# A change to a kernel

A Trainium2 kernel in raw Bass. Each change is traced through the code before it is run; then its result is given, and at the end why.

## The inputs

From the reference program:

~~~python
D_MODEL = 1024
BATCH = 1
SEQ = 256
DEPTH = 2
N_MIXERS = 2
N_RG_LAYERS = (DEPTH + 1) // 2
N_AT_LAYERS = DEPTH // 2
NORM_EPS = 1e-6
LRU_WIDTH = D_MODEL
LRU_N_BLOCKS = 4
LRU_BLOCK_W = LRU_WIDTH // LRU_N_BLOCKS
CONV_WIDTH = 4
LRU_C = 8.0
A_MIN, A_MAX = 0.9, 0.999
ATT_WIDTH = D_MODEL
N_HEADS = 8
HEAD_DIM = ATT_WIDTH // N_HEADS
ROT_DIM = HEAD_DIM // 4
ROPE_THETA = 500000.0
MOBA_BLOCK = 256
MOBA_TOPK = 3
Q_CHUNK = 16
kernel_name = "hybrid_rglru_moba_gated"
_drawn_inputs = setup_inputs
def setup_inputs(seed: int = 0) -> dict:
    key = jax.random.key(seed)
    ks = jax.random.split(key, 20)
    na, nb = N_RG_LAYERS, N_AT_LAYERS
    f32 = jnp.float32
    def nrm(k, shape, fan_in):
        return jax.random.normal(k, shape, f32) * (fan_in ** -0.5)
    a_c = jax.random.uniform(ks[9], (na, LRU_WIDTH), f32, A_MIN, A_MAX)
    a0 = a_c ** (1.0 / LRU_C)
    lam = jnp.log(a0) - jnp.log1p(-a0)
    return {
        "x": jax.random.normal(ks[0], (BATCH, SEQ, D_MODEL), f32),
        "rg_norm": 1.0 + 0.02 * jax.random.normal(ks[1], (na, D_MODEL), f32),
        "rg_w_in": nrm(ks[2], (na, D_MODEL, 2 * LRU_WIDTH), D_MODEL),
        "rg_conv_w": nrm(ks[3], (na, CONV_WIDTH, LRU_WIDTH), CONV_WIDTH),
        "rg_conv_b": 0.01 * jax.random.normal(ks[4], (na, LRU_WIDTH), f32),
        "rg_w_rgate": nrm(ks[5], (na, LRU_N_BLOCKS, LRU_BLOCK_W, LRU_BLOCK_W), LRU_BLOCK_W),
        "rg_b_rgate": 0.01 * jax.random.normal(ks[6], (na, LRU_N_BLOCKS, LRU_BLOCK_W), f32),
        "rg_w_igate": nrm(ks[7], (na, LRU_N_BLOCKS, LRU_BLOCK_W, LRU_BLOCK_W), LRU_BLOCK_W),
        "rg_b_igate": 0.01 * jax.random.normal(ks[8], (na, LRU_N_BLOCKS, LRU_BLOCK_W), f32),
        "rg_lambda": lam,
        "rg_w_out": nrm(ks[10], (na, LRU_WIDTH, D_MODEL), LRU_WIDTH),
        "at_norm": 1.0 + 0.02 * jax.random.normal(ks[11], (nb, D_MODEL), f32),
        "at_w_in": nrm(ks[12], (nb, D_MODEL, 4 * ATT_WIDTH), D_MODEL),
        "at_w_out": nrm(ks[13], (nb, ATT_WIDTH, D_MODEL), ATT_WIDTH),
        "final_norm": 1.0 + 0.02 * jax.random.normal(ks[14], (D_MODEL,), f32),
    }
def setup_inputs(seed=0):
    import zlib
    import numpy as np
    out = dict(_drawn_inputs(seed))
    spreads = {}
    factors = {'rg_norm': 6.063,
     'rg_b_rgate': 8.0,
     'rg_b_igate': 8.0,
     'at_norm': 8.0,
     'final_norm': 2.879}
    for name, (base, spread) in spreads.items():
        noise = np.random.default_rng([zlib.crc32(name.encode()), seed]).standard_normal(out[name].shape)
        drawn = base * np.exp(spread * noise) if base else spread * noise
        out[name] = __import__('jax').numpy.asarray(drawn.astype(out[name].dtype))
    for name, factor in factors.items():
        out[name] = (out[name] * factor).astype(out[name].dtype)
    return out
~~~

## The kernel

This version passes the check below. Parts that the changes do not touch are left out, as marked.

~~~python
from contextlib import ExitStack
import numpy as np
import concourse.bass as bass
from concourse import mybir
from concourse.alu_op_type import AluOpType as ALU
D = 1024
T = 256
P = 128
KT = D // P
WARM = 20
NPIECE = 4
TT = T // P
NR = 4
CW = D // NR
HT = CW // P
TAPS = 4
ROT = 32
HALF = ROT // 2
EPS = 1e-6
SCALE = float(P) ** -0.5
NTERM = 8
NCONST = TAPS + 4
CHUNK = KT * CW
GCHUNK = HT * 2 * CW
S_XQ, S_GK, S_RV, S_OG, S_O2 = range(5)
NSLOT = 5
F32, F32R, BF16 = mybir.dt.float32, mybir.dt.float32r, mybir.dt.bfloat16
ACT = mybir.ActivationFunctionType
AX = mybir.AxisListType.X
def build(nc, x_t, w_xq, w_gk, w_ri, w_v, w_og, w_o2, consts, tables, out_t):
    ctx = ExitStack()
    with ctx:
        def sb(name, cols, dt=F32):
            return ctx.enter_context(nc.sbuf_tensor(name, [P, cols], dt))
        def sem(name):
            return ctx.enter_context(nc.semaphore(name))
        raw = [sb(f"raw{j}", CHUNK) for j in range(NSLOT)]
        whi = [sb(f"whi{j}", CHUNK, F32R) for j in range(NSLOT)]
        wlo = [sb(f"wlo{j}", CHUNK, F32R) for j in range(NSLOT)]
        xt = sb("xt", KT * T)
        hhi, hlo = sb("hhi", KT * T, F32R), sb("hlo", KT * T, F32R)
        sq = sb("sq", KT * T)
        cg = sb("cg", (NCONST + 3) * KT)
        tab = sb("tab", 2 * P + 2 * TT * HALF)
        ones = sb("ones", P)
        ssum = sb("ssum", T)
        ssum2 = sb("ssum2", T)
        xn, gs = sb("xn", HT * T), sb("gs", HT * T)
        zeros = sb("zeros", 2 * T, BF16)
        warm = sb("warm", 1)
# ... lines 51 to 61 left out
        tr, ti, tg = sb("tr", HT * T), sb("ti", HT * T), sb("tg", HT * T)
        av, a2 = sb("av", HT * T), sb("a2", HT * T)
        mv, ix = sb("mv", HT * T), sb("ix", HT * T)
        uu, hh = sb("uu", HT * T), sb("hh", HT * T)
        sg, yy = sb("sg", HT * T), sb("yy", HT * T)
        yhi, ylo = sb("yhi", HT * T, F32R), sb("ylo", HT * T, F32R)
        qk = sb("qk", TT * 4 * P)
        rt, vv = mv, ix
        qT, kT = tr, ti
        pr = sb("pr", HT * 3 * P)
        pT = sb("pT", HT * 3 * P)
        mx, nb, rs, rc = (sb(n, HT * TT) for n in ("mx", "nb", "rs", "rc"))
        def psum(name):
            return ctx.enter_context(nc.psum_tensor(name, [P, 2 * T], F32))
        W = [psum(f"work{i}") for i in range(4)]
        A = [psum(f"acc{i}") for i in range(4)]
        def v3(t, n, m, at=0):
            return t[:, at:at + n * m].rearrange("p (n m) -> p n m", n=n)
        def f(t):
            return t.bitcast(F32)
        con, gn = cg[:, 0:NCONST * KT], cg[:, NCONST * KT:]
        idm, rp = tab[:, 0:2 * P], tab[:, 2 * P:]
        g_rg, g_at, g_fin = (gn[:, i * KT:(i + 1) * KT] for i in range(3))
        cos_t, sin_t = (rp[:, i * TT * HALF:(i + 1) * TT * HALF] for i in range(2))
        ident, mask = idm[:, 0:P], idm[:, P:2 * P]
        sums_before = (0, KT // 2 - 1, KT // 2 - 1 + KT - 1, KT - 2 + KT - 1)
        raw_in = [sem(f"raw_in{j}") for j in range(NSLOT)]
        x_in = [sem(f"x_in{c}") for c in range(NPIECE)]
        w0_in = [sem(f"w0_in{c}") for c in range(2)]
        hi_rdy = [sem(f"hi_rdy{j}") for j in range(NSLOT)]
        lo_rdy = [sem(f"lo_rdy{j}") for j in range(NSLOT)]
        used = [sem(f"used{j}") for j in range(NSLOT)]
        (c_in, i_in, half_hi, half_lo, diag_rdy, rb_done, rb_rdy, const_rdy, sq_rdy, ss_done, std_rdy, h_hi, h_lo, c4_rdy, ssum_step, gn_rdy, xn_rdy, lam_abs, lam_step, hb_rdy, e_lam,
         zero_done, con_v_rdy, cb_v_rdy, i_done, out_done, xc_init, conv_step, xchi_rdy,
         xclo_rdy, tr_rdy, ti_rdy, tg_rdy, a_rdy, a2_rdy, a2c_rdy, m_rdy, ix_rdy, u_rdy, scan_rdy, sg_rdy, y_rdy,
         yhi_rdy, ylo_rdy, x1_rdy, rtok_rdy, q_rdy, k_rdy, v_rdy, rope_m, rope_rdy, t_done,
         qT_rdy, kT_rdy, s_done, masked, mx_rdy, nb_rdy, exp_rdy, rc_rdy, pr_rdy, pT_done, pT_a,
         pT_v, o_done, out_w, out_rdy, xg_rdy, ssum2_step, pool_out, pool_waited, tg1_rdy) = (sem(n) for n in (
             "c_in i_in half_hi half_lo diag_rdy rb_done rb_rdy const_rdy sq_rdy ss_done std_rdy h_hi h_lo c4_rdy ssum_step gn_rdy xn_rdy lam_abs lam_step hb_rdy e_lam "
             "zero_done con_v_rdy cb_v_rdy i_done out_done xc_init conv_step xchi_rdy "
             "xclo_rdy tr_rdy ti_rdy tg_rdy a_rdy a2_rdy a2c_rdy m_rdy ix_rdy u_rdy scan_rdy sg_rdy y_rdy "
             "yhi_rdy ylo_rdy x1_rdy rtok_rdy q_rdy k_rdy v_rdy rope_m rope_rdy t_done "
             "qT_rdy kT_rdy s_done masked mx_rdy nb_rdy exp_rdy rc_rdy pr_rdy pT_done pT_a "
             "pT_v o_done out_w out_rdy xg_rdy ssum2_step pool_out pool_waited tg1_rdy").split())
        block = ctx.enter_context(nc.Block())
        @block.sync
        def _(sp):
            def load(j, n, dram, at, words=CHUNK, first=False):
                if not first:
                    sp.wait_ge(hi_rdy[j], n)
                    sp.wait_ge(lo_rdy[j], n)
                sp.dma_start(raw[j][:, 0:words],
                             dram[bass.ds(at, 1), :, :].rearrange("a p c -> p (a c)")).then_inc(raw_in[j], 16)
            for c in range(NPIECE):
                w = slice(c * KT * T // NPIECE, (c + 1) * KT * T // NPIECE)
# ... lines 117 to 121 left out
            load(S_RV, 0, w_ri, 0, GCHUNK, first=True)
            sp.dma_start(tab[:, :], tables).then_inc(i_in, 16)
            load(S_XQ, 1, w_xq, 1)
            load(S_GK, 1, w_gk, 1)
# ... lines 126 to 153 left out
        @block.gpsimd
        def _(pool):
            pool.memset(zeros[:, :], 0.0).then_inc(const_rdy, 1)
            pool.memset(ones[:, :], 1.0).then_inc(const_rdy, 1)
            pool.memset(eps[:, :], EPS).then_inc(const_rdy, 1)
            pool.memset(minus1[:, :], -1.0).then_inc(const_rdy, 1)
            ts, tt = pool.tensor_scalar, pool.tensor_tensor
            pool.wait_ge(c_in, 16)
            L8 = NR * HT
            con3 = v3(con, L8, NCONST)
            lam_in = con3[:, :, NCONST - 1]
            L = [lam[:, i * L8:(i + 1) * L8] for i in range(6)]
            steps = 0
            def chain(ins):
                nonlocal steps
                steps += 1
                ins.then_inc(lam_step, 1)
                pool.wait_ge(lam_step, steps)
            ts(v3(half_b, L8, 2), con3[:, :, TAPS + 1:TAPS + 3], 0.5, None, ALU.mult).then_inc(hb_rdy, 1)
            chain(ts(L[5], lam_in, 0.0, None, ALU.min))
            chain(ts(L[2], lam_in, 0.0, None, ALU.max))
            tt(L[0], L[5], L[2], ALU.subtract).then_inc(lam_abs, 1)
            def log_sigmoid():
                pool.wait_ge(e_lam, 1)
                e = L[1]
                chain(ts(L[2], e, 2.0, None, ALU.add))
# ... lines 180 to 189 left out
                c43 = v3(c4, L8, 2)
                ts(c43[:, :, 0], L[4], 4.0, None, ALU.mult).then_inc(c4_rdy, 1)
                ts(c43[:, :, 1], L[4], 8.0, None, ALU.mult).then_inc(c4_rdy, 1)
            log_sigmoid()
            def sum_tiles(n, tiles=KT):
                for k in range(1, tiles):
                    pool.wait_ge(sq_rdy, n * NPIECE + k // 2 + 1)
                    if k == 1 and n:
                        pool.wait_ge(ss_done, n)
                    if k > 1:
                        pool.wait_ge(ssum_step, sums_before[n] + k - 1)
                    a = sq[:, 0:T] if k == 1 else ssum[:, :]
                    tt(ssum[:, :], a, sq[:, k * T:(k + 1) * T], ALU.add).then_inc(ssum_step, 1)
            def waited():
                pool.sem_inc(pool_waited, 1)
            def conv_start(r):
                pool.wait_ge(con_v_rdy, r + 1)
                pool.wait_ge(xn_rdy, r + 1)
                waited()
                for m in range(HT):
                    c0 = m * NCONST
                    ts(xc[:, m * T:(m + 1) * T], xn[:, m * T:(m + 1) * T], con_v[:, c0 + TAPS - 1:c0 + TAPS],
                       con_v[:, c0 + TAPS:c0 + TAPS + 1], ALU.mult, ALU.add).then_inc(xc_init, 1)
            def split_lo(j, n, words=CHUNK):
                pool.wait_ge(hi_rdy[j], n + 1)
                tt(wlo[j][:, 0:words], raw[j][:, 0:words], f(whi[j])[:, 0:words], ALU.subtract).then_inc(lo_rdy[j], 1)
            def round1(r, first=False):
                pool.wait_ge(ix_rdy, r + 1)
                conv_start(r + 1)
                split_lo(S_RV, r + 1, GCHUNK)
                pool.wait_ge(tg_rdy, r + 1)
                waited()
                ts(tg[:, :], tg[:, :], 1.0, 1.0, ALU.mult, ALU.add).then_inc(tg1_rdy, 1)
                if not first:
                    pool.wait_ge(y_rdy, r)
                pool.wait_ge(tg1_rdy, r + 1)
                tt(sg[:, :], tg[:, :], gs[:, :], ALU.mult).then_inc(sg_rdy, 1)
# ... lines 227 to 237 left out
            sum_tiles(2, KT // 2)
            pool.wait_ge(xg_rdy, NPIECE)
            pool.wait_ge(rb_rdy, 3)
            s = slice((NPIECE - 1) * 2 * T, NPIECE * 2 * T)
            tt(v3(sq, 2, T, s.start), v3(xt, 2, T, s.start),
               rinv[:, :].rearrange("p (a t) -> p a t", a=1).to_broadcast([P, 2, T]), ALU.mult).then_inc(pool_out, 1)
        @block.tensor
        def _(pe):
            def mm(o, w, x, start=False, stop=False):
                return pe.matmul(o, w, x, start=start, stop=stop, skip_group_check=True)
            def split3(o, ahi, alo, bhi, blo, start, stop):
                mm(o, ahi, bhi, start=start)
                mm(o, ahi, blo)
                return mm(o, alo, bhi, stop=stop)
            def chunk_ready(j, n):
                pe.wait_ge(hi_rdy[j], n + 1)
                pe.wait_ge(lo_rdy[j], n + 1)
            def project(j, n, bank, wait_h=0, between={}, halves=None):
                if halves is None:
                    chunk_ready(j, n)
                for k in range(KT):
                    if k in between:
                        between[k]()
                    if halves is not None and k % (KT // 2) == 0:
                        pe.wait_ge(half_hi, halves + 2 * k // KT + 1)
                        pe.wait_ge(half_lo, halves + 2 * k // KT + 1)
                    if wait_h:
                        pe.wait_ge(h_hi, (wait_h - 1) * KT + k + 1)
                        pe.wait_ge(h_lo, (wait_h - 1) * KT + k + 1)
                    for m in range(HT):
                        w = slice(k * CW + m * P, k * CW + m * P + P)
                        h = slice(k * T, (k + 1) * T)
                        last = split3(bank[:, m * T:(m + 1) * T], whi[j][:, w], wlo[j][:, w], hhi[:, h], hlo[:, h],
                                      k == 0 and m == 0, k == KT - 1)
                last.then_inc(used[j], 1)
            def project_tok(j, n, bank, wait_h=0, between={}):
                chunk_ready(j, n)
                for k in range(KT):
                    if k in between:
                        between[k]()
                    if wait_h:
                        pe.wait_ge(h_hi, (wait_h - 1) * KT + k + 1)
                        pe.wait_ge(h_lo, (wait_h - 1) * KT + k + 1)
                    for t in range(TT):
                        w = slice(k * CW, (k + 1) * CW)
                        h = slice(k * T + t * P, k * T + t * P + P)
                        last = split3(bank[:, t * CW:(t + 1) * CW], hhi[:, h], hlo[:, h], whi[j][:, w], wlo[j][:, w],
                                      k == 0 and t == 0, k == KT - 1)
                last.then_inc(used[j], 1)
            def clear_acc():
                for a in A:
                    last = mm(a[:, :], zeros[:, 0:P], zeros[:, :], start=True)
                last.then_inc(zero_done, 1)
            def project_out(j, n, yn, last_of_layer=False, y_hi=yhi, y_lo=ylo, between={}):
                chunk_ready(j, n)
                pe.wait_ge(yhi_rdy, yn + 1)
                pe.wait_ge(ylo_rdy, yn + 1)
                for c in range(KT):
                    if c in between:
# ... lines 297 to 302 left out
                    if last_of_layer and c % 2 == 1 and c < KT - 1:
                        last.then_inc(out_done, 1)
                last.then_inc(used[j], 1)
            def sum_squares(n, bank, parts):
                pe.wait_ge(ssum_step, sums_before[n + 1])
                if len(parts) > 1:
                    pe.wait_ge(ssum2_step, KT // 2 - 1)
                for a in parts:
                    for t in range(TT):
                        last = mm(bank[:, t:t + 1], a[:, t * P:(t + 1) * P], ones[:, 0:1],
                                  start=a is ssum and t == 0, stop=a is parts[-1])
                last.then_inc(ss_done, 1)
            def sum_last_squares():
                for k in range(KT // 2, KT + 1):
                    if k == KT:
                        pe.wait_ge(ssum_step, sums_before[3])
                    elif k % 2 == 0:
                        pe.wait_ge(sq_rdy, 2 * NPIECE + k // 2 + 1)
                    for t in range(TT):
                        a, at = (sq, k * T) if k < KT else (ssum, 0)
                        last = mm(W[1][:, t:t + 1], a[:, at + t * P:at + (t + 1) * P], ones[:, 0:1],
                                  start=k == KT // 2 and t == 0, stop=k == KT)
                last.then_inc(ss_done, 1)
            def broadcast_rms(n, bank):
                pe.wait_ge(diag_rdy, n + 1)
                mm(bank[:, 0:T], ones[:, :], diag[:, :], start=True, stop=True).then_inc(rb_done, 1)
# ... lines 329 to 348 left out
            def next_branch(r):
                pe.wait_ge(xn_rdy, r)
                project(S_XQ, r, W[0])
            def this_gate(r):
                pe.wait_ge(gn_rdy, r)
                project(S_GK, r, W[1])
            project(S_XQ, 0, W[0], wait_h=1, halves=0)
            project(S_GK, 0, W[1], halves=2, between={5: lambda: sum_squares(0, W[3], (ssum, ssum2))})
            broadcast_rms(0, W[3])
# ... lines 358 to 370 left out
            def pv(r):
                pe.wait_ge(pT_a, r + 1)
                pe.wait_ge(pT_v, r + 1)
                for h in range(HT):
                    mm(W[1][:, h * T:(h + 1) * T], vv[:, h * P:(h + 1) * P], pT[:, h * 3 * P:h * 3 * P + T], start=True)
                    last = mm(W[1][:, h * T + P:(h + 1) * T], vv[:, CW + h * P:CW + (h + 1) * P],
                              pT[:, h * 3 * P + T:(h + 1) * 3 * P], stop=True)
                last.then_inc(o_done, 1)
            def scores(r):
                pe.wait_ge(qT_rdy, r + 1)
                pe.wait_ge(kT_rdy, r + 1)
                pe.wait_ge(v_rdy, r + 1)
                for h, b in ((0, 3), (1, 0)):
                    mm(W[b][:, 0:P], qT[:, h * T:h * T + P], kT[:, h * T:h * T + P], start=True, stop=True)
                    mm(W[b][:, P:3 * P], qT[:, h * T + P:(h + 1) * T], kT[:, h * T:(h + 1) * T],
                       start=True, stop=True).then_inc(s_done, 1)
            def key(r):
                pe.wait_ge(gn_rdy, r + NR)
                project_tok(S_GK, r + NR, W[2])
            def attend(r, first=False):
                n = r + NR
                if not first:
                    pe.wait_ge(pT_v, r)
                project_tok(S_RV, n, W[3])
                pe.wait_ge(rope_rdy, r + 1)
                if first:
                    pe.wait_ge(rb_rdy, 2)
                else:
                    pe.wait_ge(y_rdy, r + NR)
                for b, g0 in ((0, 0), (1, 2)):
                    for h in range(HT):
                        for t in range(TT):
                            last = pe.transpose(W[b][:, h * T + t * P:h * T + (t + 1) * P],
                                                qk[:, (t * 4 + g0 + h) * P:(t * 4 + g0 + h + 1) * P], ident)
                last.then_inc(t_done, 1)
                pe.wait_ge(k_rdy, r + 1)
                project(S_OG, n - 1, W[2], between={2: lambda: scores(r)})
                for h, b in ((0, 1), (1, 3)):
                    pe.wait_ge(pr_rdy, 4 * r + 2 * h + 2)
                    for i in range(3):
                        s = slice((h * 3 + i) * P, (h * 3 + i + 1) * P)
                        last = pe.transpose(W[b][:, i * P:(i + 1) * P], pr[:, s], ident)
                    last.then_inc(pT_done, 1)
            def next_query(r):
                pe.wait_ge(exp_rdy, 4 * r)
                project_tok(S_XQ, r + NR, W[0])
            pe.wait_ge(xn_rdy, NR)
            project_tok(S_XQ, NR, W[0], wait_h=2)
            pe.wait_ge(gn_rdy, NR)
            pe.wait_ge(tr_rdy, NR)
            project_tok(S_GK, NR, W[2], between={2: lambda: sum_squares(1, W[1], (ssum,)), 5: lambda: broadcast_rms(1, W[1])})
            clear_acc()
            pe.wait_ge(ti_rdy, NR)
            attend(0, first=True)
            next_query(1)
            pv(0)
            with pe.Fori(1, NR - 1) as r:
# ... lines 428 to 439 left out
        def _(act):
            def split_hi(j, n, words=CHUNK, slot_free=False):
                act.wait_ge(raw_in[j], 16 * n if j == S_XQ else 16 * n + 16)
                if not slot_free:
                    act.wait_ge(used[j], n)
                nc.scalar.activation(whi[j][:, 0:words], raw[j][:, 0:words], ACT.Copy).then_inc(hi_rdy[j], 1)
            act.dma_start(cg[:, :], consts).then_inc(c_in, 16)
            act.wait_ge(const_rdy, 3)
            nc.scalar.activation(warm[:, :], eps[:, :], ACT.Exp)
            L8 = NR * HT
            act.wait_ge(c_in, 16)
            def h_high(k, gain):
                nc.scalar.activation(hhi[:, k * T:(k + 1) * T], xt[:, k * T:(k + 1) * T], ACT.Copy,
                                     scale=gain[:, k:k + 1]).then_inc(h_hi, 1)
            def squares(c):
                s = slice(c * KT * T // NPIECE, (c + 1) * KT * T // NPIECE)
                nc.scalar.activation(sq[:, s], xt[:, s], ACT.Square).then_inc(sq_rdy, 1)
            def half_high(j, c):
                w = slice(c * CHUNK // 2, (c + 1) * CHUNK // 2)
                nc.scalar.activation(whi[j][:, w], raw[j][:, w], ACT.Copy).then_inc(half_hi, 1)
            def halves_high(j, before, between=None):
                half_high(j, 0)
                if between:
                    between()
                half_high(j, 1)
                act.wait_ge(half_hi, before + 2)
                act.sem_inc(hi_rdy[j], 1)
# ... lines 467 to 487 left out
            def rms(n, bank):
                act.wait_ge(ss_done, n + 1)
                nc.scalar.activation(rtok[:, 0:TT], bank[:, 0:TT], ACT.Sqrt, bias=eps[:, :], scale=1.0 / D)\
                    .then_inc(std_rdy, 1)
            def keep_rms(n, bank):
                act.wait_ge(rb_done, n + 1)
                nc.scalar.activation(rinv[:, :], bank[:, 0:T], ACT.Copy).then_inc(rb_rdy, 1)
# ... lines 495 to 499 left out
            def round1(r, first=False, last=False):
                def gate_tanh():
                    act.wait_ge(gn_rdy, r + 1)
                    if not first:
                        act.wait_ge(sg_rdy, r)
                    nc.scalar.activation(tg[:, :], gs[:, :], ACT.Tanh, scale=0.5).then_inc(tg_rdy, 1)
# ... lines 506 to 522 left out
                for i, (dst, rdy) in enumerate(((a2, a2_rdy), (av, a_rdy))):
                    for m in range(HT):
                        c = cb_v[:, HT * 2 + m * 2 + 1 - i:HT * 2 + m * 2 + 2 - i]
                        nc.scalar.activation(dst[:, m * T:(m + 1) * T], tr[:, m * T:(m + 1) * T], ACT.Exp,
                                             bias=c, scale=c).then_inc(rdy, 1)
                if not last:
                    gate_tanh()
# ... lines 530 to 532 left out
                if not first:
                    act.wait_ge(u_rdy, r)
                nc.scalar.activation(mv[:, :], a2[:, :], ACT.Sqrt, bias=1.0, scale=-1.0).then_inc(m_rdy, 1)
                if last:
                    gate_tanh()
# ... lines 538 to 546 left out
            round1(NR - 1, last=True)
            act.wait_ge(used[S_GK], NR)
            for c in range(NPIECE):
                act.wait_ge(x1_rdy, c + 1)
                h_high(2 * c, g_at)
                h_high(2 * c + 1, g_at)
                squares(c)
            rms(1, W[1])
            split_hi(S_RV, NR)
            act.wait_ge(rtok_rdy, 2)
            def token_scaled(dst, bank, rdy):
                for t in range(TT):
                    ins = nc.scalar.activation(dst(t), bank[:, t * CW:(t + 1) * CW], ACT.Copy,
                                               scale=rtok[:, TT + t:TT + t + 1])
                ins.then_inc(rdy, 1)
            def query(r):
                act.wait_ge(used[S_XQ], r + NR + 1)
                token_scaled(lambda t: qk[:, t * 4 * P:t * 4 * P + CW], W[0], q_rdy)
            def round2(r, first=False, last=False):
                n = r + NR
                split_hi(S_OG, n - 1)
                if first:
                    keep_rms(1, W[1])
                act.wait_ge(used[S_GK], n + 1)
                token_scaled(lambda t: qk[:, t * 4 * P + CW:(t + 1) * 4 * P], W[2], k_rdy)
                if not first:
                    split_hi(S_O2, r)
                act.wait_ge(used[S_RV], n + 1)
                if not first:
                    act.wait_ge(o_done, r)
                token_scaled(lambda t: vv[:, t * CW:(t + 1) * CW], W[3], v_rdy)
                act.wait_ge(t_done, r + 1)
                if not first:
                    act.wait_ge(s_done, 2 * r)
                nc.scalar.activation(qT[:, :], W[0][:, :], ACT.Copy).then_inc(qT_rdy, 1)
                split_hi(S_XQ, n + 1)
                for h, b in ((0, 3), (1, 0)):
                    act.wait_ge(nb_rdy, 2 * r + h + 1)
                    if not first:
                        act.wait_ge(pT_done, 2 * r)
                        act.wait_ge(rc_rdy, 2 * r)
                    for t in range(TT):
                        s = slice(0, P) if t == 0 else slice(P, 3 * P)
                        nc.scalar.activation(pr[:, h * 3 * P + s.start:h * 3 * P + s.stop], W[b][:, s], ACT.Exp,
                                             bias=nb[:, h * TT + t:h * TT + t + 1], scale=SCALE,
                                             accum_out=rs[:, h * TT + t:h * TT + t + 1]).then_inc(exp_rdy, 1)
                act.wait_ge(pT_done, 2 * r + 1)
                nc.scalar.activation(pT[:, 0:3 * P], W[1][:, 0:3 * P], ACT.Copy).then_inc(pT_a, 1)
                act.wait_ge(gn_rdy, n + 1)
                nc.scalar.activation(tg[:, :], gs[:, :], ACT.Tanh, scale=0.5).then_inc(tg_rdy, 1)
                if not last:
                    split_hi(S_GK, n + 1)
                    split_hi(S_RV, n + 1)
                    query(r + 1)
            query(0)
            round2(0, first=True)
            with act.Fori(1, NR - 1) as r:
                round2(r)
            round2(NR - 1, last=True)
            nc.scalar.activation(warm[:, :], eps[:, :], ACT.Sqrt)
            for c in range(NPIECE):
                act.wait_ge(x1_rdy, NPIECE + c + 1)
                squares(c)
            rms(2, W[1])
            keep_rms(2, W[1])
        @block.vector
        def _(dve):
            tt, stt, ts = nc.vector.tensor_tensor, nc.vector.scalar_tensor_tensor, nc.vector.tensor_scalar
            def split_lo(j, n, words=CHUNK):
                dve.wait_ge(hi_rdy[j], n + 1)
                tt(wlo[j][:, 0:words], raw[j][:, 0:words], f(whi[j])[:, 0:words], ALU.subtract)\
                    .then_inc(lo_rdy[j], 1)
            dve.wait_ge(c_in, 16)
            def h_low(k, gain, n):
                s = slice(k * T, (k + 1) * T)
                dve.wait_ge(h_hi, n * KT + k + 1)
                stt(hlo[:, s], xt[:, s], gain[:, k:k + 1], f(hhi)[:, s], ALU.mult, ALU.subtract).then_inc(h_lo, 1)
            def half_low(j, c, n):
                w = slice(c * CHUNK // 2, (c + 1) * CHUNK // 2)
                dve.wait_ge(half_hi, n)
                tt(wlo[j][:, w], raw[j][:, w], f(whi[j])[:, w], ALU.subtract).then_inc(half_lo, 1)
            def both_halves(j, n):
                dve.wait_ge(half_lo, n)
                dve.sem_inc(lo_rdy[j], 1)
# ... lines 631 to 638 left out
            def inverse_rms(n):
                dve.wait_ge(std_rdy, n + 1)
                if n:
                    dve.wait_ge(rb_done, n)
                nc.vector.reciprocal(rtok[:, TT:2 * TT], rtok[:, 0:TT]).then_inc(rtok_rdy, 1)
                dve.wait_ge(rtok_rdy, n + 1)
                for t in range(TT):
                    ins = ts(diag[:, t * P:(t + 1) * P], ident, rtok[:, TT + t:TT + t + 1], None, ALU.mult)
                ins.then_inc(diag_rdy, 1)
# ... lines 648 to 660 left out
            def normalise(dst, bank):
                return tt(v3(dst, HT, T), v3(bank, HT, T),
                          rinv[:, :].rearrange("p (a t) -> p a t", a=1).to_broadcast([P, HT, T]), ALU.mult)
            def branch(r, bank):
                nc.vector.tensor_copy(con_v[:, :], v3(con, NR, HT * NCONST)[:, bass.ds(r, 1), :]
                                      .rearrange("p a c -> p (a c)")).then_inc(con_v_rdy, 1)
                dve.wait_ge(used[S_XQ], r + 1)
                normalise(xn, bank).then_inc(xn_rdy, 1)
            def gate(r):
                dve.wait_ge(used[S_GK], r + 1)
                normalise(gs, W[1]).then_inc(gn_rdy, 1)
            def conv(r):
                dve.wait_ge(con_v_rdy, r + 1)
                dve.wait_ge(xn_rdy, r + 1)
                for i in range(1, TAPS):
                    for m in range(HT):
                        dve.wait_ge(xc_init, HT * r + m + 1)
                        if i > 1:
                            dve.wait_ge(conv_step, 6 * r + (i - 2) * HT + m + 1)
                        c = m * NCONST + TAPS - 1 - i
                        o = xc[:, m * T + i:(m + 1) * T]
                        stt(o, xn[:, m * T:(m + 1) * T - i], con_v[:, c:c + 1], o, ALU.mult, ALU.add)\
                            .then_inc(conv_step, 1)
            def y_split(n, other):
                y_hi, y_lo = (xchi, xclo) if other else (yhi, ylo)
                dve.wait_ge(y_rdy, n + 1)
                nc.vector.tensor_copy(y_hi[:, :], yy[:, :]).then_inc(yhi_rdy, 1)
                dve.wait_ge(yhi_rdy, n + 1)
                tt(y_lo[:, :], yy[:, :], f(y_hi)[:, :], ALU.subtract).then_inc(ylo_rdy, 1)
            def gate_constants(r):
                for src, at in ((half_b, 0), (c4, HT * 2)):
                    nc.vector.tensor_copy(cb_v[:, at:at + HT * 2], v3(src, NR, HT * 2)[:, bass.ds(r, 1), :]
                                          .rearrange("p a c -> p (a c)")).then_inc(cb_v_rdy, 1)
            def conv_split(r):
                dve.wait_ge(conv_step, 6 * r + 6)
                nc.vector.tensor_copy(xchi[:, :], xc[:, :]).then_inc(xchi_rdy, 1)
                dve.wait_ge(xchi_rdy, r + 1)
                tt(xclo[:, :], xc[:, :], f(xchi)[:, :], ALU.subtract).then_inc(xclo_rdy, 1)
# ... lines 699 to 706 left out
            def round1(r, first=False, last=False):
# ... lines 708 to 736 left out
                if last:
                    dve.wait_ge(tg_rdy, r + 1)
                    dve.wait_ge(gn_rdy, r + 1)
                    stt(sg[:, :], tg[:, :], 1.0, gs[:, :], ALU.add, ALU.mult).then_inc(sg_rdy, 1)
                dve.wait_ge(scan_rdy, HT * (r + 1))
                dve.wait_ge(sg_rdy, r + 1)
                stt(yy[:, :], hh[:, :], 0.5, sg[:, :], ALU.mult, ALU.mult).then_inc(y_rdy, 1)
                if not last:
                    gate_constants(r + 1)
                    split_lo(S_OG, r)
                if not first and not last:
                    dve.wait_ge(used[S_OG], r)
                y_split(r, last)
                if last:
# ... lines 751 to 755 left out
            def residual(c, n):
                if c < 3:
                    dve.wait_ge(out_done, 3 * n + c + 1)
                else:
                    dve.wait_ge(*((used[S_XQ], 2 * NR + 1) if n else (used[S_O2], 1)))
                s = slice(c * 2 * T, (c + 1) * 2 * T)
                tt(xt[:, s], A[c][:, :], xt[:, s], ALU.add).then_inc(x1_rdy, 1)
            for c in range(5):
                if c < 4:
                    residual(c, 0)
                if c > 0:
                    for k in (2 * c - 2, 2 * c - 1):
                        dve.wait_ge(x1_rdy, c)
                        h_low(k, g_at, 1)
            inverse_rms(1)
            def silu_out(r, first=False, last=False):
                dve.wait_ge(o_done, r + 1)
                dve.wait_ge(sg_rdy, NR + r + 1)
                stt(yy[:, :], W[1][:, :], 0.5, sg[:, :], ALU.mult, ALU.mult).then_inc(y_rdy, 1)
                if not first and not last:
                    dve.wait_ge(used[S_O2], r + 1)
                y_split(NR + r, last)
            qk4 = qk[:, :].rearrange("p (t g d) -> p t g d", t=TT, g=4)
            x1v, x2v = qk4[:, :, :, 0:HALF], qk4[:, :, :, HALF:ROT]
            rt5 = rt[:, :].rearrange("p (i t g d) -> p i t g d", i=4, t=TT, g=4)
            def table(t):
                return t.rearrange("p (t a d) -> p t a d", t=TT, a=1).to_broadcast([P, TT, 4, HALF])
            def round2(r, first=False, last=False):
                n = r + NR
                if first:
                    split_lo(S_RV, n)
                split_lo(S_OG, n - 1)
                dve.wait_ge(q_rdy, r + 1)
                dve.wait_ge(k_rdy, r + 1)
                for i, (a, b) in enumerate(((x1v, cos_t), (x2v, sin_t), (x2v, cos_t), (x1v, sin_t))):
                    tt(rt5[:, i, :, :, :], a, table(b), ALU.mult).then_inc(rope_m, 1)
                dve.wait_ge(rope_m, 4 * r + 4)
                tt(x1v, rt5[:, 0, :, :, :], rt5[:, 1, :, :, :], ALU.subtract)
                tt(x2v, rt5[:, 2, :, :, :], rt5[:, 3, :, :, :], ALU.add).then_inc(rope_rdy, 1)
                if not first:
                    split_lo(S_O2, r)
                dve.wait_ge(t_done, r + 1)
                nc.vector.tensor_copy(kT[:, :], W[1][:, :]).then_inc(kT_rdy, 1)
                for h, b in ((0, 3), (1, 0)):
                    dve.wait_ge(s_done, 2 * r + h + 1)
                    dia = W[b][:, :].rearrange("p (n m) -> p n m", n=2)[:, :, 0:P]
                    tt(dia, dia, mask.rearrange("p (a m) -> p a m", a=1).to_broadcast([P, 2, P]), ALU.add)\
                        .then_inc(masked, 1)
                    dve.wait_ge(masked, 2 * r + h + 1)
                    nc.vector.reduce_max(mx[:, h * TT:h * TT + 1], W[b][:, 0:P], AX).then_inc(mx_rdy, 1)
                    nc.vector.reduce_max(mx[:, h * TT + 1:h * TT + 2], W[b][:, P:3 * P], AX).then_inc(mx_rdy, 1)
                    dve.wait_ge(mx_rdy, 4 * r + 2 * h + 2)
                    ts(nb[:, h * TT:(h + 1) * TT], mx[:, h * TT:(h + 1) * TT], -SCALE, None, ALU.mult)\
                        .then_inc(nb_rdy, 1)
                for h in range(HT):
                    dve.wait_ge(exp_rdy, 4 * r + 2 * h + 2)
                    nc.vector.reciprocal(rc[:, h * TT:(h + 1) * TT], rs[:, h * TT:(h + 1) * TT]).then_inc(rc_rdy, 1)
                    dve.wait_ge(rc_rdy, 2 * r + h + 1)
                    for t in range(TT):
                        s = slice(h * 3 * P, h * 3 * P + P) if t == 0 else slice(h * 3 * P + P, (h + 1) * 3 * P)
                        ts(pr[:, s], pr[:, s], rc[:, h * TT + t:h * TT + t + 1], None, ALU.mult).then_inc(pr_rdy, 1)
                if first:
                    dve.wait_ge(rb_rdy, 2)
                dve.wait_ge(used[S_OG], n)
                normalise(gs, W[2]).then_inc(gn_rdy, 1)
                dve.wait_ge(pT_done, 2 * r + 2)
                nc.vector.tensor_copy(pT[:, 3 * P:6 * P], W[3][:, 0:3 * P]).then_inc(pT_v, 1)
                if not first:
                    split_lo(S_XQ, n + 1)
                dve.wait_ge(tg_rdy, NR + r + 1)
                dve.wait_ge(gn_rdy, n + 1)
                stt(sg[:, :], tg[:, :], 1.0, gs[:, :], ALU.add, ALU.mult).then_inc(sg_rdy, 1)
                if not last:
                    split_lo(S_GK, n + 1)
                    split_lo(S_RV, n + 1)
                silu_out(r, first, last)
# ... lines 832 to 842 left out
            inverse_rms(2)
            dve.wait_ge(rb_rdy, 3)
            for c in range(NPIECE - 1):
                dve.wait_ge(xg_rdy, c + 1)
                tt(v3(sq, 2, T, c * 2 * T), v3(xt, 2, T, c * 2 * T),
                   rinv[:, :].rearrange("p (a t) -> p a t", a=1).to_broadcast([P, 2, T]), ALU.mult).then_inc(out_rdy, 1)
def kernel(x, rg_norm, rg_w_in, rg_conv_w, rg_conv_b, rg_w_rgate, rg_b_rgate, rg_w_igate, rg_b_igate, rg_lambda,
           rg_w_out, at_norm, at_w_in, at_w_out, final_norm):
# ... lines 851 to 854 left out
    def chunks(w):
        n = w.shape[1] // CW
        return w.reshape(KT, P, n, CW).transpose(2, 1, 0, 3).reshape(n, P, CHUNK)
    def rows(w):
        return w.reshape(NR, HT, P, D).transpose(0, 2, 1, 3).reshape(NR, P, CHUNK)
    out1, out2 = rows(np.asarray(rg_w_out)[0]), rows(np.asarray(at_w_out)[0])
    w_in, w_at = chunks(np.asarray(rg_w_in)[0]), chunks(np.asarray(at_w_in)[0])
    ri = np.stack([np.asarray(rg_w_rgate)[0], np.asarray(rg_w_igate)[0]], 2)
    ri = ri.reshape(NR, HT, P, 2 * CW).transpose(0, 2, 1, 3).reshape(NR, P, GCHUNK)
    per_channel = np.stack([*np.asarray(rg_conv_w)[0], np.asarray(rg_conv_b)[0], np.asarray(rg_b_rgate)[0].reshape(D),
                            np.asarray(rg_b_igate)[0].reshape(D), np.asarray(rg_lambda)[0]])
    inv_freq = f32(500000.0) ** (-np.arange(0, ROT, 2, dtype=f32) / f32(ROT))
    ang = np.arange(T, dtype=f32)[:, None] * inv_freq[None, :]
    rope = np.stack([np.cos(ang), np.sin(ang)]).astype(f32).reshape(2, TT, P, HALF).transpose(2, 0, 1, 3)
    causal = np.where(np.tril(np.ones((P, P), bool)), f32(0), f32(-3e38)).astype(f32)
    arrays = {
        "x_t": np.asarray(x)[0].T.reshape(KT, P, T).transpose(1, 0, 2).reshape(P, KT * T),
        "w_xq": np.concatenate([w_in[:NR], w_at[:NR], out2[NR - 1:]]),
        "w_gk": np.concatenate([w_in[NR:], w_at[NR:2 * NR]]),
        "w_ri": ri,
        "w_v": w_at[2 * NR:3 * NR],
        "w_og": np.concatenate([out1[:NR - 1], w_at[3 * NR:]]),
        "w_o2": np.concatenate([out1[NR - 1:], out2[:NR - 1]]),
        "consts": np.concatenate([
            per_channel.reshape(NCONST, KT, P).transpose(2, 1, 0).reshape(P, KT * NCONST),
            np.stack([np.asarray(rg_norm)[0], np.asarray(at_norm)[0], np.asarray(final_norm)])
              .reshape(3, KT, P).transpose(2, 0, 1).reshape(P, 3 * KT)], 1),
        "tables": np.concatenate([np.eye(P, dtype=f32), causal, rope.reshape(P, 2 * TT * HALF)], 1),
    }
    arrays = {k: c(v) for k, v in arrays.items()}
    nc = bacc.Bacc("TRN2", target_bir_lowering=False, num_devices=1)
    ins = [nc.dram_tensor(k, v.shape, mybir.dt.from_np(v.dtype), kind="ExternalInput").ap() for k, v in arrays.items()]
    out = nc.dram_tensor("out_t", (P, KT * T), F32, kind="ExternalOutput").ap()
    build(nc, *ins, out)
# ... lines 889 to 892 left out
~~~

## The check

Each version is built for the chip and then run in the instruction-level simulator with its race detector on. The run must end, and the outputs must be finite and agree with the reference within bounds. A version can fail by a data race, a semaphore race, a deadlock, NaN or inf, wrong values, a read of memory that it has not written, or a refusal by the build. The simulator fills memory that was never written with NaN and refuses most reads of bytes that still belong to an earlier tile.

## Change 1, to the kernel above

~~~diff
--- before.py
+++ after.py
@@ -16,6 +16,7 @@
 TAPS = 4
 ROT = 32
 HALF = ROT // 2
+RTOP = 2 * ROT - HALF
 EPS = 1e-6
 SCALE = float(P) ** -0.5
 NTERM = 8
@@ -41,7 +42,7 @@
         hhi, hlo = sb("hhi", KT * T, F32R), sb("hlo", KT * T, F32R)
         sq = sb("sq", KT * T)
         cg = sb("cg", (NCONST + 3) * KT)
-        tab = sb("tab", 2 * P + 2 * TT * HALF)
+        tab = sb("tab", 2 * P + 2 * T)
         ones = sb("ones", P)
         ssum = sb("ssum", T)
         ssum2 = sb("ssum2", T)
@@ -65,8 +66,8 @@
         uu, hh = sb("uu", HT * T), sb("hh", HT * T)
         sg, yy = sb("sg", HT * T), sb("yy", HT * T)
         yhi, ylo = sb("yhi", HT * T, F32R), sb("ylo", HT * T, F32R)
-        qk = sb("qk", TT * 4 * P)
-        rt, vv = mv, ix
+        rot = sb("rot", HT * T)
+        vv = ix
         qT, kT = tr, ti
         pr = sb("pr", HT * 3 * P)
         pT = sb("pT", HT * 3 * P)
@@ -82,7 +83,7 @@
         con, gn = cg[:, 0:NCONST * KT], cg[:, NCONST * KT:]
         idm, rp = tab[:, 0:2 * P], tab[:, 2 * P:]
         g_rg, g_at, g_fin = (gn[:, i * KT:(i + 1) * KT] for i in range(3))
-        cos_t, sin_t = (rp[:, i * TT * HALF:(i + 1) * TT * HALF] for i in range(2))
+        cos_t, sin_t = (rp[:, i * T:(i + 1) * T] for i in range(2))
         ident, mask = idm[:, 0:P], idm[:, P:2 * P]
         sums_before = (0, KT // 2 - 1, KT // 2 - 1 + KT - 1, KT - 2 + KT - 1)
         raw_in = [sem(f"raw_in{j}") for j in range(NSLOT)]
@@ -94,13 +95,13 @@
         (c_in, i_in, half_hi, half_lo, diag_rdy, rb_done, rb_rdy, const_rdy, sq_rdy, ss_done, std_rdy, h_hi, h_lo, c4_rdy, ssum_step, gn_rdy, xn_rdy, lam_abs, lam_step, hb_rdy, e_lam,
          zero_done, con_v_rdy, cb_v_rdy, i_done, out_done, xc_init, conv_step, xchi_rdy,
          xclo_rdy, tr_rdy, ti_rdy, tg_rdy, a_rdy, a2_rdy, a2c_rdy, m_rdy, ix_rdy, u_rdy, scan_rdy, sg_rdy, y_rdy,
-         yhi_rdy, ylo_rdy, x1_rdy, rtok_rdy, q_rdy, k_rdy, v_rdy, rope_m, rope_rdy, t_done,
+         yhi_rdy, ylo_rdy, x1_rdy, rtok_rdy, q_rdy, k_rdy, v_rdy, rope_step,
          qT_rdy, kT_rdy, s_done, masked, mx_rdy, nb_rdy, exp_rdy, rc_rdy, pr_rdy, pT_done, pT_a,
          pT_v, o_done, out_w, out_rdy, xg_rdy, ssum2_step, pool_out, pool_waited, tg1_rdy) = (sem(n) for n in (
              "c_in i_in half_hi half_lo diag_rdy rb_done rb_rdy const_rdy sq_rdy ss_done std_rdy h_hi h_lo c4_rdy ssum_step gn_rdy xn_rdy lam_abs lam_step hb_rdy e_lam "
              "zero_done con_v_rdy cb_v_rdy i_done out_done xc_init conv_step xchi_rdy "
              "xclo_rdy tr_rdy ti_rdy tg_rdy a_rdy a2_rdy a2c_rdy m_rdy ix_rdy u_rdy scan_rdy sg_rdy y_rdy "
-             "yhi_rdy ylo_rdy x1_rdy rtok_rdy q_rdy k_rdy v_rdy rope_m rope_rdy t_done "
+             "yhi_rdy ylo_rdy x1_rdy rtok_rdy q_rdy k_rdy v_rdy rope_step "
              "qT_rdy kT_rdy s_done masked mx_rdy nb_rdy exp_rdy rc_rdy pr_rdy pT_done pT_a "
              "pT_v o_done out_w out_rdy xg_rdy ssum2_step pool_out pool_waited tg1_rdy").split())
         block = ctx.enter_context(nc.Block())
@@ -157,6 +158,7 @@
             pool.memset(ones[:, :], 1.0).then_inc(const_rdy, 1)
             pool.memset(eps[:, :], EPS).then_inc(const_rdy, 1)
             pool.memset(minus1[:, :], -1.0).then_inc(const_rdy, 1)
+            pool.memset(rot[:, :], 0.0).then_inc(const_rdy, 1)
             ts, tt = pool.tensor_scalar, pool.tensor_tensor
             pool.wait_ge(c_in, 16)
             L8 = NR * HT
@@ -270,14 +272,9 @@
                         last = split3(bank[:, m * T:(m + 1) * T], whi[j][:, w], wlo[j][:, w], hhi[:, h], hlo[:, h],
                                       k == 0 and m == 0, k == KT - 1)
                 last.then_inc(used[j], 1)
-            def project_tok(j, n, bank, wait_h=0, between={}):
+            def project_tok(j, n, bank):
                 chunk_ready(j, n)
                 for k in range(KT):
-                    if k in between:
-                        between[k]()
-                    if wait_h:
-                        pe.wait_ge(h_hi, (wait_h - 1) * KT + k + 1)
-                        pe.wait_ge(h_lo, (wait_h - 1) * KT + k + 1)
                     for t in range(TT):
                         w = slice(k * CW, (k + 1) * CW)
                         h = slice(k * T + t * P, k * T + t * P + P)
@@ -386,25 +383,18 @@
                        start=True, stop=True).then_inc(s_done, 1)
             def key(r):
                 pe.wait_ge(gn_rdy, r + NR)
-                project_tok(S_GK, r + NR, W[2])
+                project(S_GK, r + NR, W[2])
             def attend(r, first=False):
                 n = r + NR
                 if not first:
                     pe.wait_ge(pT_v, r)
                 project_tok(S_RV, n, W[3])
-                pe.wait_ge(rope_rdy, r + 1)
+                pe.wait_ge(k_rdy, r + 1)
+                project(S_OG, n - 1, W[2], between={2: lambda: scores(r)})
                 if first:
                     pe.wait_ge(rb_rdy, 2)
                 else:
                     pe.wait_ge(y_rdy, r + NR)
-                for b, g0 in ((0, 0), (1, 2)):
-                    for h in range(HT):
-                        for t in range(TT):
-                            last = pe.transpose(W[b][:, h * T + t * P:h * T + (t + 1) * P],
-                                                qk[:, (t * 4 + g0 + h) * P:(t * 4 + g0 + h + 1) * P], ident)
-                last.then_inc(t_done, 1)
-                pe.wait_ge(k_rdy, r + 1)
-                project(S_OG, n - 1, W[2], between={2: lambda: scores(r)})
                 for h, b in ((0, 1), (1, 3)):
                     pe.wait_ge(pr_rdy, 4 * r + 2 * h + 2)
                     for i in range(3):
@@ -413,12 +403,12 @@
                     last.then_inc(pT_done, 1)
             def next_query(r):
                 pe.wait_ge(exp_rdy, 4 * r)
-                project_tok(S_XQ, r + NR, W[0])
+                project(S_XQ, r + NR, W[0])
             pe.wait_ge(xn_rdy, NR)
-            project_tok(S_XQ, NR, W[0], wait_h=2)
+            project(S_XQ, NR, W[0], wait_h=2)
             pe.wait_ge(gn_rdy, NR)
             pe.wait_ge(tr_rdy, NR)
-            project_tok(S_GK, NR, W[2], between={2: lambda: sum_squares(1, W[1], (ssum,)), 5: lambda: broadcast_rms(1, W[1])})
+            project(S_GK, NR, W[2], between={2: lambda: sum_squares(1, W[1], (ssum,)), 5: lambda: broadcast_rms(1, W[1])})
             clear_acc()
             pe.wait_ge(ti_rdy, NR)
             attend(0, first=True)
@@ -559,26 +549,17 @@
                     ins = nc.scalar.activation(dst(t), bank[:, t * CW:(t + 1) * CW], ACT.Copy,
                                                scale=rtok[:, TT + t:TT + t + 1])
                 ins.then_inc(rdy, 1)
-            def query(r):
-                act.wait_ge(used[S_XQ], r + NR + 1)
-                token_scaled(lambda t: qk[:, t * 4 * P:t * 4 * P + CW], W[0], q_rdy)
             def round2(r, first=False, last=False):
                 n = r + NR
                 split_hi(S_OG, n - 1)
                 if first:
                     keep_rms(1, W[1])
-                act.wait_ge(used[S_GK], n + 1)
-                token_scaled(lambda t: qk[:, t * 4 * P + CW:(t + 1) * 4 * P], W[2], k_rdy)
                 if not first:
                     split_hi(S_O2, r)
                 act.wait_ge(used[S_RV], n + 1)
                 if not first:
                     act.wait_ge(o_done, r)
                 token_scaled(lambda t: vv[:, t * CW:(t + 1) * CW], W[3], v_rdy)
-                act.wait_ge(t_done, r + 1)
-                if not first:
-                    act.wait_ge(s_done, 2 * r)
-                nc.scalar.activation(qT[:, :], W[0][:, :], ACT.Copy).then_inc(qT_rdy, 1)
                 split_hi(S_XQ, n + 1)
                 for h, b in ((0, 3), (1, 0)):
                     act.wait_ge(nb_rdy, 2 * r + h + 1)
@@ -597,8 +578,6 @@
                 if not last:
                     split_hi(S_GK, n + 1)
                     split_hi(S_RV, n + 1)
-                    query(r + 1)
-            query(0)
             round2(0, first=True)
             with act.Fori(1, NR - 1) as r:
                 round2(r)
@@ -775,27 +754,31 @@
                 if not first and not last:
                     dve.wait_ge(used[S_O2], r + 1)
                 y_split(NR + r, last)
-            qk4 = qk[:, :].rearrange("p (t g d) -> p t g d", t=TT, g=4)
-            x1v, x2v = qk4[:, :, :, 0:HALF], qk4[:, :, :, HALF:ROT]
-            rt5 = rt[:, :].rearrange("p (i t g d) -> p i t g d", i=4, t=TT, g=4)
-            def table(t):
-                return t.rearrange("p (t a d) -> p t a d", t=TT, a=1).to_broadcast([P, TT, 4, HALF])
+            def on_heads(table, at, n):
+                return table[at:at + n, :].rearrange("p (a t) -> p a t", a=1).to_broadcast([n, HT, T])
+            def rotate(r, steps, slot, bank, dst, read, rdy):
+                dve.wait_ge(used[slot], r + NR + 1)
+                normalise(dst, bank).then_inc(read, 1)
+                dve.wait_ge(read, r + 1)
+                def part(x, at, n):
+                    return x[at:at + n, :].rearrange("p (a t) -> p a t", a=HT)
+                for src, to in ((0, ROT), (ROT, 0)):
+                    tt(part(rot, to, HALF), part(dst, src, HALF), on_heads(sin_t, src, HALF), ALU.mult)\
+                        .then_inc(rope_step, 1)
+                tt(part(dst, 0, RTOP), part(dst, 0, RTOP), on_heads(cos_t, 0, RTOP), ALU.mult).then_inc(rope_step, 1)
+                dve.wait_ge(rope_step, 6 * r + steps + 3)
+                tt(dst[0:RTOP, :], dst[0:RTOP, :], rot[0:RTOP, :], ALU.add).then_inc(rdy, 1)
             def round2(r, first=False, last=False):
                 n = r + NR
                 if first:
                     split_lo(S_RV, n)
+                    dve.wait_ge(rb_rdy, 2)
+                    dve.wait_ge(const_rdy, 5)
+                rotate(r, 0, S_XQ, W[0], qT, q_rdy, qT_rdy)
                 split_lo(S_OG, n - 1)
-                dve.wait_ge(q_rdy, r + 1)
-                dve.wait_ge(k_rdy, r + 1)
-                for i, (a, b) in enumerate(((x1v, cos_t), (x2v, sin_t), (x2v, cos_t), (x1v, sin_t))):
-                    tt(rt5[:, i, :, :, :], a, table(b), ALU.mult).then_inc(rope_m, 1)
-                dve.wait_ge(rope_m, 4 * r + 4)
-                tt(x1v, rt5[:, 0, :, :, :], rt5[:, 1, :, :, :], ALU.subtract)
-                tt(x2v, rt5[:, 2, :, :, :], rt5[:, 3, :, :, :], ALU.add).then_inc(rope_rdy, 1)
+                rotate(r, 3, S_GK, W[2], kT, k_rdy, kT_rdy)
                 if not first:
                     split_lo(S_O2, r)
-                dve.wait_ge(t_done, r + 1)
-                nc.vector.tensor_copy(kT[:, :], W[1][:, :]).then_inc(kT_rdy, 1)
                 for h, b in ((0, 3), (1, 0)):
                     dve.wait_ge(s_done, 2 * r + h + 1)
                     dia = W[b][:, :].rearrange("p (n m) -> p n m", n=2)[:, :, 0:P]
@@ -814,8 +797,6 @@
                     for t in range(TT):
                         s = slice(h * 3 * P, h * 3 * P + P) if t == 0 else slice(h * 3 * P + P, (h + 1) * 3 * P)
                         ts(pr[:, s], pr[:, s], rc[:, h * TT + t:h * TT + t + 1], None, ALU.mult).then_inc(pr_rdy, 1)
-                if first:
-                    dve.wait_ge(rb_rdy, 2)
                 dve.wait_ge(used[S_OG], n)
                 normalise(gs, W[2]).then_inc(gn_rdy, 1)
                 dve.wait_ge(pT_done, 2 * r + 2)
@@ -859,14 +840,21 @@
         return w.reshape(NR, HT, P, D).transpose(0, 2, 1, 3).reshape(NR, P, CHUNK)
     out1, out2 = rows(np.asarray(rg_w_out)[0]), rows(np.asarray(at_w_out)[0])
     w_in, w_at = chunks(np.asarray(rg_w_in)[0]), chunks(np.asarray(at_w_in)[0])
+    qk_heads = (2 * NR, P, KT, HT, P)
     ri = np.stack([np.asarray(rg_w_rgate)[0], np.asarray(rg_w_igate)[0]], 2)
     ri = ri.reshape(NR, HT, P, 2 * CW).transpose(0, 2, 1, 3).reshape(NR, P, GCHUNK)
     per_channel = np.stack([*np.asarray(rg_conv_w)[0], np.asarray(rg_conv_b)[0], np.asarray(rg_b_rgate)[0].reshape(D),
                             np.asarray(rg_b_igate)[0].reshape(D), np.asarray(rg_lambda)[0]])
     inv_freq = f32(500000.0) ** (-np.arange(0, ROT, 2, dtype=f32) / f32(ROT))
     ang = np.arange(T, dtype=f32)[:, None] * inv_freq[None, :]
-    rope = np.stack([np.cos(ang), np.sin(ang)]).astype(f32).reshape(2, TT, P, HALF).transpose(2, 0, 1, 3)
+    cos, sin = np.cos(ang).astype(f32).T, np.sin(ang).astype(f32).T
+    rope = np.zeros((P, 2, T), f32)
+    rope[HALF:ROT, 0] = 1
+    for at, sign in ((0, 1), (ROT, -1)):
+        rope[at:at + HALF, 0], rope[at:at + HALF, 1] = cos, sign * sin
+    dims = np.r_[0:HALF, ROT:ROT + HALF, HALF:ROT, ROT + HALF:P]
     causal = np.where(np.tril(np.ones((P, P), bool)), f32(0), f32(-3e38)).astype(f32)
+    w_at[:2 * NR] = w_at[:2 * NR].reshape(qk_heads)[..., dims].reshape(2 * NR, P, CHUNK)
     arrays = {
         "x_t": np.asarray(x)[0].T.reshape(KT, P, T).transpose(1, 0, 2).reshape(P, KT * T),
         "w_xq": np.concatenate([w_in[:NR], w_at[:NR], out2[NR - 1:]]),
@@ -879,7 +867,7 @@
             per_channel.reshape(NCONST, KT, P).transpose(2, 1, 0).reshape(P, KT * NCONST),
             np.stack([np.asarray(rg_norm)[0], np.asarray(at_norm)[0], np.asarray(final_norm)])
               .reshape(3, KT, P).transpose(2, 0, 1).reshape(P, 3 * KT)], 1),
-        "tables": np.concatenate([np.eye(P, dtype=f32), causal, rope.reshape(P, 2 * TT * HALF)], 1),
+        "tables": np.concatenate([np.eye(P, dtype=f32), causal, rope.reshape(P, 2 * T)], 1),
     }
     arrays = {k: c(v) for k, v in arrays.items()}
     nc = bacc.Bacc("TRN2", target_bir_lowering=False, num_devices=1)
~~~

### Trace

1. The diff, hunk by hunk.
- `RTOP` = 64 − 16 = 48.
- `tab` grows to 768 columns; `cos_t` and `sin_t` become [128, 256] each.
- `qk` (1024 columns) and the alias `rt` go; `rot` (512 columns) comes.
- `rope_m`, `rope_rdy`, `t_done` go; `rope_step` comes.
- Pool: `memset(rot)`, fifth increment of `const_rdy`.
- PE: q and k use `project` (dims on partitions) into W[0] and W[2]; the q/k transposes go; the `rb_rdy`/`y_rdy` wait moves behind `project(S_OG)`.
- ACT: `query`, the k `token_scaled` and the `qT` copy go, with their waits.
- DVE: new `rotate` writes `qT`, `kT`, `rot`, increments `q_rdy`, `k_rdy`, `rope_step`, `qT_rdy`, `kT_rdy`; the `rb_rdy` wait moves to the top of round 0.
- Host: new rope table, q/k columns permuted by `dims`.

2. Space. SBUF: −1024 + 512 + 448 columns, a net shrink. PSUM is unchanged.

3. Values. `dims` puts x1 on partitions 0..15, plain dims 32..47 on 16..31, x2 on 32..47. The loop writes rot[32:48] = x1·sin and rot[0:16] = x2·(−sin). The cos table is cos, 1, cos on 0..15, 16..31, 32..47. After the add: x1·cos − x2·sin, plain + 0, x2·cos + x1·sin. rot[16:32] is written only by the memset. q and k share the permutation, so the dot product holds. `rinv` is per token along the free axis, which fits `project`'s layout [dim, m·T + token] and what `scores` slices.

4. Operand legality. The sin multiplies read `dst` and `sin_t` from the same start (0, or 32) and write at the other; both SBUF inputs start in one quadrant, which is the condition the Trainium skill's page "VectorE: DVE Perf Modes" sets. The 48-partition operations start at 0. `normalise` has one PSUM input. The 16-partition move across quadrants starts at 0 and 32; on a build limit for that the Trainium skill does not say.

5. Counts. `rope_step` gains 3 per `rotate`: round 0 waits 3 then 6, round 3 waits 21 then 24; these match. `q_rdy`, `k_rdy`, `qT_rdy`, `kT_rdy` gain 1 per round against waits of r+1. `const_rdy` ≥ 5 is the full count, so the memset of `rot` is covered. ACT's wait for 3 is unchanged, and the new increment comes last on Pool.

6. Deadlock in round 0? `rb_rdy` ≥ 2 needs ACT's `keep_rms(1)`, after `split_hi(S_OG, 3)`, which needs `used[S_OG]` ≥ 3 from layer 1, and `rb_done` ≥ 2, from `broadcast_rms(1)` after `inverse_rms(1)`, earlier on DVE. PE waits `k_rdy` ≥ 1 after `project_tok(S_RV, 4)`; DVE does `split_lo(S_RV, 4)` first, and `split_lo(S_OG, 3)` precedes the k rotation. Later rounds: `used[S_XQ]` ≥ r+5 comes from `next_query(r)`, needing `split_lo(S_XQ)`. The PE loop body is left out. No printed cycle appears.

7. PSUM banks.
- W[0]: `scores` overwrites it after `qT_rdy`, which follows the normalising read through `read` and `rope_step`. `next_query` waits `exp_rdy` 4r.
- W[2]: `project(S_OG)` waits `k_rdy`, now incremented by the read itself. `key` waits `gn_rdy`.
- W[1]: the probability transposes follow the moved `rb_rdy`/`y_rdy` wait; `pv` waits `pT_a`.
- W[3]: `scores` waits `v_rdy`; `project_tok` waits `pT_v`.
Each has its line.

8. Cross-engine reuse of `qT`, `kT` in round r ≥ 1. The removed `act.wait_ge(s_done, 2 * r)` guarded `scores(r−1)` reading `qT`. DVE itself waited `s_done` ≥ 2(r−1)+2 in the previous round, which covers both heads. In round 0, `qT` is `tr`, last read by ACT's Exp in `round1(3)`, and `kT` is `ti`. `rb_rdy` ≥ 2 comes from a later ACT instruction and `sg_rdy`/`tg_rdy` ≥ 4 likewise; the exact waits on `a_rdy` lie in the left-out part of `round1`.

9. Inside one `rotate`, with `dst` = `qT`, r = 0. Instruction 1 reads dst[0:16]; instruction 2 reads dst[32:48]; instruction 3, `tt(part(dst, 0, RTOP), part(dst, 0, RTOP), on_heads(cos_t...` writes dst[0:48]. Is there a wait between 2 and 3? The nearest waits are `dve.wait_ge(read, r + 1)` before 1 and `dve.wait_ge(rope_step, 6 * r + steps + 3)` after 3. So the overwrite follows the reads in queue order only. The old code put all four products in `rt` and waited `rope_m` before overwriting `x1v`, `x2v`; that separation is gone. The Trainium skill's page "PSUM — Partial Sum Buffer" calls the VectorE queue strict FIFO, which orders issue. Its page "VectorE: DVE Perf Modes" describes an unheld instruction starting before earlier ones finish; instruction 3 starts its input in quadrant 0 after one in quadrant 1, so by that model it is held on the chip, but the model is no semaphore and the page says no vendor document describes it.

10. Between the two rotations. The q add reads rot[0:48] and increments `qT_rdy`. The k rotation then writes rot[32:48] and rot[0:16]. DVE never waits `qT_rdy`. Between them stand `split_lo(S_OG)`, `normalise` and `dve.wait_ge(k_rdy, r + 1)`. That wait is met by a later DVE instruction completing, so it closes the hazard if DVE completes in order. The k add to the next round's q rotation has many such waits (`masked`, `mx_rdy`).

11. How is a same-engine write after read treated in the printed code? Pool's `round1` waits before `ts(tg, tg)` and after; ACT waits its own producers; `inverse_rms` and `conv` wait on read-after-write. No printed pair in the passing version overwrites, with no wait, what the adjacent instruction reads: `dia` in place is one instruction, and `mx` is rewritten only after `s_done` and `masked` waits. In `conv`, i = 1 to 3 chains on `conv_step`. Step 9's pair is therefore the first of its kind, and nothing printed orders the completion of the reads before the write.

12. Weighing. Values, counts, banks and first writes close. The open item is step 9: on every round, first in round 0 on `qT`, the cos multiply overwrites dst[0:48] with no semaphore after the two sin multiplies that read it. Queue order makes the write physically late, and a detector that accepts queue order for write-after-read would let the version pass; a build refusal of the shifted partitions is a smaller possibility. The forecast is a reported data race on `qT` at that instruction.

Verdict before the run: it fails with a data race (chance of passing: 40 in 100).

### Result

The version failed with a data race.

~~~text
RaceCondition: Single-core race (core 0)
WRITE(tr) without proper synchronization with prior op READ(tr) which is DVE instruction #133, but this WRITE is only synchronized with DVE instructions through #132.
Prior Instruction I-2453 : DVE TensorTensor wait:S[q_rdy]>=1 out=[dt.float32@rot_set+16384:[[512, 16], [1, 512]]] in=[dt.float32@tr_set:[[512, 16], [1, 512]], dt.float32@tab_set+512:[[768, 16], [0, 2], [1, 256]]] op=AluOpType.mult  update:S[rope_step]++1
Current Instruction I-2455 : DVE TensorTensor out=[dt.float32@tr_set:[[512, 48], [1, 512]]] in=[dt.float32@tr_set:[[512, 48], [1, 512]], dt.float32@tab_set+256:[[768, 48], [0, 2], [1, 256]]] op=AluOpType.mult  update:S[rope_step]++1
~~~

## Trying a fix

Step 9 found this fault. I-2455, the cosine multiply, writes `tr`, the storage of `qT`, while I-2453, DVE instruction #133, may still read it; the wait on `q_rdy` synchronizes only through #132. A wait for both sine multiplies must precede the overwrite, in both rotations.

~~~diff
--- before.py
+++ after.py
@@ -766,4 +766,5 @@
                     tt(part(rot, to, HALF), part(dst, src, HALF), on_heads(sin_t, src, HALF), ALU.mult)\
                         .then_inc(rope_step, 1)
+                dve.wait_ge(rope_step, 6 * r + steps + 2)
                 tt(part(dst, 0, RTOP), part(dst, 0, RTOP), on_heads(cos_t, 0, RTOP), ALU.mult).then_inc(rope_step, 1)
                 dve.wait_ge(rope_step, 6 * r + steps + 3)
~~~

The new wait asks for 2 and 5 in round 0 and for 20 and 23 in round 3, each reached by the two sine multiplies just before it, so it adds no deadlock. It serves `qT` and `kT` alike. The `k_rdy` wait already covers the earlier read of `rot`. The main risk is a second race in round 0 on `ti`, or in the loop, that the stop at I-2455 hid; left-out waits decide that. Chance of passing: 83 in 100.

The patched version passed the check.

The run confirms the cause: with the wait the race report is gone and no second one shows, on `ti` or in the loop; the patched version was not run on a chip. The patch cures the fault, since each wait needs both sine multiplies complete. It keeps the whole change. The printed code shows no other place to mend.

## Why change 1 failed

The rule comes from the message: between two DVE instructions, a write after a read needs synchronization, and queue order does not count. The original kernel kept its products in `rt` and waited `rope_m` ≥ 4r+4 before overwriting `x1v` and `x2v`.

Harm on a chip is not settled. The Trainium skill's page "VectorE: DVE Perf Modes" gives measurements of read-after-write staleness on one engine, and by its hold model the quadrant change would hold the cosine multiply until the sine multiplies have finished. By that model the added wait changes no order on the chip; it states the order that the code otherwise leaves to the hold.

The trace in hindsight. Step 9 decided it. Step 5's counts (3, 6, 21, 24) hold on recount. Step 8 has one slip, which decides nothing: `sg_rdy` ≥ 4 does not come from an ACT instruction but from DVE's own `stt` in the last `round1`, behind its wait on `tg_rdy`; `rb_rdy` and `tg_rdy` do come from ACT. Step 8 also rested on left-out `round1` lines, step 6 on the left-out PE loop body, and step 11's claim that the pair is the first of its kind covers printed code only. The result settles step 12's doubt: the detector does not accept queue order for write-after-read between these two DVE instructions. The patched version keeps step 10's reuse of `rot` with only the `k_rdy` wait, and step 4's writes shifted across quadrants, so the detector and the build accept both.

To carry over. When a change has a DVE instruction overwrite bytes that earlier DVE instructions read, in place or not, check that a wait ahead of the write covers those reads. It may be a wait on the readers' own increments or, as with `k_rdy` for `rot`, on that of a later DVE instruction. A wait placed after the write protects only what comes after that wait.
